# A change to a kernel

A Trainium2 kernel in raw Bass. Each change is traced through the code before it is run; then its result is given, and at the end why.

## The inputs

From the reference program:

~~~python
D_MODEL = 1024
BATCH = 1
SEQ = 2048
DEPTH = 2
DEC_BATCH = 8
DEC_SEQ = 4
PAST_LEN = 4096
PAGE_SIZE = 128
HEAD_DIM = 128
H_A = 4
H_B = 4
H_C = 4
H_D = 4
W_A = H_A * HEAD_DIM
W_B = H_B * HEAD_DIM
W_C = H_C * HEAD_DIM
W_D = H_D * HEAD_DIM
CONV_W = 4
CHUNK = 64
Q_BLOCK = 128
D_BRANCHES = ((128, 1), (512, 4), (2048, 16))
D_WIN_MAX = 2048
RET_DECAY_EXP0 = 5.0
ALIBI_MAX_BIAS = 8.0
FORGET_BIAS_INIT = 3.0
EPS = 1e-6
N_EVEN = (DEPTH + 1) // 2
N_ODD = DEPTH // 2
EVEN_SPLITS = (W_A, W_A, W_A, W_A, H_A, H_A, W_B, W_B, W_B, W_B)
ODD_SPLITS = (W_C, W_C, W_C, W_C, H_C, W_D, W_D, W_D, W_D)
EVEN_IN = 4 * W_A + 2 * H_A + 4 * W_B
ODD_IN = 4 * W_C + H_C + 4 * W_D
kernel_name = 'hybrid_deltanet_retention_fox_dilated_step'
F32 = jnp.float32
~~~

The reference program's inputs, by name, type and shape:

~~~text
x_prompt: float32 [1, 2048, 1024]
x_sample: float32 [8, 4, 1024]
cache_fox_k: float32 [320, 1, 128, 4, 128]
cache_fox_v: float32 [320, 1, 128, 4, 128]
cache_fox_logf: float32 [320, 1, 128, 4]
page_table: int32 [8, 32]
cache_win_k: float32 [1, 8, 2048, 4, 128]
cache_win_v: float32 [1, 8, 2048, 4, 128]
state_delta: float32 [1, 8, 4, 128, 128]
state_delta_conv: float32 [1, 8, 3, 1536]
state_ret: float32 [1, 8, 4, 128, 128]
norm_even: float32 [1, 1024]
w_in_even: float32 [1, 1024, 4104]
conv_w: float32 [1, 4, 1536]
a_log: float32 [1, 4]
dt_bias: float32 [1, 4]
a_norm: float32 [1, 128]
b_norm: float32 [1, 512]
w_out_even: float32 [1, 1024, 1024]
norm_odd: float32 [1, 1024]
w_in_odd: float32 [1, 1024, 4100]
c_q_norm: float32 [1, 128]
c_k_norm: float32 [1, 128]
f_bias: float32 [1, 4]
d_q_norm: float32 [1, 128]
d_k_norm: float32 [1, 128]
w_out_odd: float32 [1, 1024, 1024]
~~~

## The kernel

This version passes the check below. Parts that the changes do not touch are left out, as marked.

~~~python
from contextlib import ExitStack
import numpy as np
import concourse.bass as bass
from concourse import mybir
from concourse.alu_op_type import AluOpType as ALU
F32 = mybir.dt.float32
I32 = mybir.dt.int32
ACT = mybir.ActivationFunctionType
X = mybir.AxisListType.X
P = 128
D_MODEL = 1024
KT = D_MODEL // P
T = 2048
TILES = T // P
B = 8
# ... lines 16 to 18 left out
CH = 416
NC = NT // CH
H = 4
# ... lines 22 to 34 left out
def shape_constants():
# ... lines 36 to 74 left out
    names, cols, at = {}, [], 0
# ... lines 76 to 92 left out
    ret = np.zeros((H, P, RET), f)
# ... lines 94 to 108 left out
RET = 324
# ... lines 110 to 113 left out
def repeat(ap, axis, n):
    ap = ap.unsqueeze(axis)
    shape = list(ap.shape)
    shape[axis] = n
    return ap.broadcast_to(shape)
def clear(nc, sems):
    with nc.Block() as block:
        @block.gpsimd
        def _(pool):
            for s in sems[0::5]:
                pool.sem_clear(s)
        @block.vector
        def _(dve):
            for s in sems[1::5]:
                dve.sem_clear(s)
        @block.scalar
        def _(act):
            for s in sems[2::5]:
                act.sem_clear(s)
        @block.sync
        def _(sp):
            for s in sems[3::5]:
                sp.sem_clear(s)
        @block.tensor
        def _(pe):
            for s in sems[4::5]:
                pe.sem_clear(s)
class Chip:
    pass
def opening(nc, k, io):
    with ExitStack() as c:
        sem = lambda n: c.enter_context(nc.semaphore(n))
        sbuf = lambda n, s: c.enter_context(nc.sbuf_tensor(n, s, F32))[:]
        SLOTS = 6
        held = lambda n: k.held.enter_context(nc.semaphore(n))
        x_loaded = [(held if i % 2 else sem)(f"x_loaded{i}") for i in range(SLOTS)]
# ... lines 150 to 153 left out
        s = {n: sem(n) for n in names}
# ... lines 155 to 198 left out
        def _(pool):
# ... lines 200 to 203 left out
            wv = io.w_in_even[0].rearrange("(k p) c -> p k c", p=P)
            pool.dma_start(gw[:, :, 0:2 * H], wv[:, :, 2048:2056]).then_inc(s["gw_loaded"], 16)
            pool.dma_start(k.g_even, io.norm_even[0].rearrange("(k p) -> p k", p=P)).then_inc(s["gw_loaded"], 16)
# ... lines 207 to 212 left out
            pool.wait_ge(s["w_scaled"], 1)
# ... lines 214 to 259 left out
        def _(dve):
# ... lines 261 to 264 left out
            for t in range(TILES + 1):
# ... lines 266 to 272 left out
                if t == 10:
                    dve.wait_ge(s["gw_loaded"], 64)
                    dve.tensor_tensor(gw, gw, repeat(k.g_even, 2, 32), ALU.mult).then_inc(s["gw_scaled"], 1)
# ... lines 276 to 278 left out
            dve.tensor_tensor(diag, repeat(k.c("ident"), 1, TILES + 1), repeat(rcol, 2, P), ALU.mult).then_inc(s["diag_made"], 1)
# ... lines 280 to 287 left out
            dve.tensor_tensor(z, logit[:, H:, :], repeat(heads[:, 1, :], 2, TILES + 1), ALU.add).then_inc(s["logits"], 1)
            dve.wait_ge(s["spread"], 5)
            for n in range(2):
                dve.tensor_copy(k.rstd[:, n * 512:(n + 1) * 512], k.ps[n]).then_inc(s["rstd_kept"], 1)
            dve.tensor_copy(k.rstd[:, T:NT], k.ps[7][:, 0:TS]).then_inc(s["rstd_kept"], 1)
# ... lines 293 to 307 left out
        def _(act):
# ... lines 309 to 325 left out
            for n in range(2, 4):
                act.copy(k.rstd[:, n * 512:(n + 1) * 512], k.ps[n]).then_inc(s["rstd_kept"], 1)
# ... lines 328 to 334 left out
    clear(nc, x_loaded + list(s.values()))
def head_weights(k, io, branch, col, w_loaded, w_scaled):
    layer = 0 if branch in EVEN_OFF else 1
    wv = (io.w_in_even if layer == 0 else io.w_in_odd)[0].rearrange("(k p) c -> p k c", p=P)
    offs = (EVEN_OFF if layer == 0 else ODD_OFF)[branch]
    gain = k.g_even if layer == 0 else k.g_odd
    def sync(sp):
        for m in range(4):
            sp.dma_start(k.w[:, :, m * P:(m + 1) * P], wv[:, :, bass.ds(col + offs[m], P)]).then_inc(w_loaded, 16)
    def gpsimd(pool):
        pool.wait_ge(w_loaded, 64)
        pool.tensor_tensor(k.w[:, :, :], k.w[:, :, :], repeat(gain, 2, 4 * P), ALU.mult).then_inc(w_scaled, 1)
        pool.wait_ge(w_scaled, 1)
    return sync, gpsimd
PROJ = 4 * NC
SUMS = 2
def feature_sums(pe, k, src):
    for n in range(NC):
        last = pe.matmul(k.ps[SUMS + n][:, 0:CH], k.c("ones"), src[:, n * CH:(n + 1) * CH], start=True, stop=True)
    return last
def silu_gate(act, k, taken, done, before):
    for n in range(NC):
        act.wait_ge(taken, before + 3 * NC + n + 1)
        act.activation(k.qkvz[:, 3, n * CH:(n + 1) * CH], k.qkvz[:, 3, n * CH:(n + 1) * CH], ACT.Silu).then_inc(done, 1)
class Order:
    def __init__(self, eng, sem):
        self.eng, self.sem, self.n = eng, sem, 0
    def after(self, ins):
        ins.then_inc(self.sem, 1)
        self.n += 1
        self.eng.wait_ge(self.sem, self.n)
def next_weights(branch, u):
# ... lines 367 to 382 stand in the diff
        pe.wait_ge(s["proj_taken"], PROJ * u + at - 1)
    for j in range(KT):
        last = pe.matmul(k.ps[banks[at % 2]][:, 0:CH], k.w[:, j, m * P:(m + 1) * P],
                         k.xT[:, j, n * CH:(n + 1) * CH], start=(j == 0), stop=(j == KT - 1))
    last.then_inc(s["proj_ready"], 1)
def take_projection(dve, k, s, u, at, dst, banks=(0, 1)):
    m, n = divmod(at, NC)
    dve.wait_ge(s["proj_ready"], PROJ * u + at + 1)
    for out, a, b in dst(m, n):
        r = k.rstd[:, n * CH + a:n * CH + b]
        src = k.ps[banks[at % 2]][:, a:b]
        if len(out.shape) == 3:
            r = r.rearrange("p (x y) -> p x y", y=L)
            src = src.rearrange("p (x y) -> p x y", y=L)
        last = dve.tensor_tensor(out, src, r, ALU.mult)
    last.then_inc(s["proj_taken"], 1)
def heads_A(nc, k, io):
    with ExitStack() as c:
        sbuf = lambda n, s: c.enter_context(nc.sbuf_tensor(n, s, F32))[:]
        sem = lambda n: c.enter_context(nc.semaphore(n))
# ... lines 403 to 409 left out
        parts = (slice(0, EARLY * CH), slice(EARLY * CH, NT))
        post = (more.rearrange("p m n -> p (m n)")[:, 0:EARLY * CH], raw[:, 1, EARLY * CH:NT])
        Kt, Vb, XT, QK, WK = [(kept[:, i, :], more[:, 3 + i, :]) for i in range(4)] + [(more[:, 7, :], sbuf("wk", [P, G * P]))]
        hcol = sbuf("hcol", [P, 4, 17])
        S = sbuf("S", [P, 2, P])
# ... lines 415 to 421 left out
        Q = k.qkvz
        def place_projection(m, n):
            if m == 3:
                return [(Q[:, 3, n * CH:(n + 1) * CH], 0, CH)]
            if n < NC - 1:
                return [(raw[:, m, 3 + n * CH:3 + (n + 1) * CH], 0, CH)]
            return [(raw[:, m, 3 + n * CH:3 + T], 0, T - n * CH),
                    (raw[:, m, 3 + T:].rearrange("p (b r) -> p b r", r=7)[:, :, 3:7], T - n * CH, CH)]
# ... lines 430 to 435 left out
        s = {n: sem(n) for n in names}
        block = c.enter_context(nc.Block())
        PER = {"g_loaded": 16, "s_loaded": 16, "conv_done": 3, "conv_kept": 3, "conv_turned": 3, "conv_out": 1, "silu_done": 3, "sq_done": 2,
# ... lines 439 to 443 left out
        base = lambda u, n: PER[n] * u
        u_bank, s_bank, o_bank = k.ps[0][:, 0:P], k.ps[0][:, P:2 * P], k.ps[1][:, 0:P]
        FIRST, SECOND, SUM = range(3)
        place = lambda n, h2: (k.ps[2 + 2 * h2][:, 0:2 * P], k.ps[3 + 2 * h2][:, 2 * P:4 * P], k.ps[3 + 2 * h2][:, 0:2 * P])[n]
# ... lines 448 to 475 left out
        def _(pe):
            used = used_s = 0
            for h in range(H):
# ... lines 479 to 483 left out
                for at in range(PROJ):
                    if at == 0 and h:
                        pe.wait_ge(s["w_scaled"], h)
# ... lines 487 to 497 left out
                def recur(step):
# ... lines 499 to 510 left out
                    else:
                        pe.wait_ge(s["u_kept"], base(h, "u_kept") + tile + 1)
                        pe.matmul(s_bank, Kt[f][:, sl], u, start=True, stop=True).then_inc(s["s_made"], 1)
                        pe.matmul(o_bank, u, QK[f][:, sl], start=False, stop=True).then_inc(s["o_made"], 1)
                def early_sums(chunks):
                    pe.wait_ge(s["post_sq"], base(h, "post_sq") + 1)
                    for n in chunks:
                        if n >= 2:
                            pe.wait_ge(s["post_ln"], base(h, "post_ln") + n - 1)
                        pe.matmul(k.ps[4 + n % 2][:, 0:CH], k.c("ones"), post[0][:, n * CH:(n + 1) * CH], start=True, stop=True).then_inc(s["post_ss"], 1)
# ... lines 521 to 610 left out
                last.then_inc(s["o_made"], 1)
# ... lines 612 to 621 left out
        def _(dve):
            d = Order(dve, s["dve_order"])
            seen = 0
            for h in range(H):
# ... lines 626 to 659 left out
                def norm(m):
                    dve.wait_ge(s["root_done"], base(h, "root_done") + m + 1)
                    dve.scalar_tensor_tensor(Q[:, m, :], Q[:, m, :], SCALE if m == 0 else 1.0, squares[m], ALU.mult, ALU.mult).then_inc(s["normed"], 1)
# ... lines 663 to 682 left out
                def finish(i):
                    dve.wait_ge(s["post_root"], base(h, "post_root") + i + 1)
                    out = O[:, parts[i]]
                    d.after(dve.scalar_tensor_tensor(out, out, k.vec[:, 0:1], post[i], ALU.mult, ALU.mult))
                    dve.wait_ge(s["gate_done"], base(h, "gate_done") + NC)
                    dve.tensor_tensor(out, out, Q[:, 3, parts[i]], ALU.mult).then_inc(s["post_ready"], 1)
# ... lines 689 to 696 left out
                for gi, (t0, ng, w) in enumerate(groups):
# ... lines 698 to 739 left out
                    def take(todo):
                        nonlocal seen, step
                        for h2, half in enumerate(halves):
                            seen += 1
                            dve.wait_ge(s["product"], seen)
                            for fn in todo:
                                last = fn(h2, half)
                            last.then_inc(s["operand"], 1)
                        if step < last_step:
                            next_state(step)
                            step += 1
# ... lines 751 to 789 left out
                dve.wait_ge(s["o_made"], base(h, "o_made") + TILES + 1)
# ... lines 791 to 799 left out
        def _(act):
            made = 0
            for h in range(H):
                for m in range(2):
                    act.wait_ge(s["conv_done"], base(h, "conv_done") + m + 1)
                    act.activation(Q[:, m, :], Q[:, m, :], ACT.Silu).then_inc(s["silu_done"], 1)
                    act.wait_ge(s["silu_done"], base(h, "silu_done") + m + 1)
                    act.activation(squares[m], Q[:, m, :], ACT.Square).then_inc(s["sq_done"], 1)
                    act.wait_ge(s["ss_done"], base(h, "ss_done") + m + 1)
                    for n in range(NC):
                        act.activation(squares[m][:, n * CH:(n + 1) * CH], k.ps[SUMS + n][:, 0:CH], ACT.Ln, bias=k.eps).then_inc(s["ln_done"], 1)
# ... lines 811 to 818 left out
                act.activation(Q[:, 2, :], Q[:, 2, :], ACT.Silu).then_inc(s["silu_done"], 1)
                silu_gate(act, k, s["proj_taken"], s["gate_done"], PROJ * h)
                def log_sums(chunks):
                    for n in chunks:
# ... lines 823 to 825 left out
                        act.activation(post[i][:, at:at + CH], k.ps[4 + n % 2][:, 0:CH], ACT.Ln, bias=k.eps, scale=1.0 / P).then_inc(s["post_ln"], 1)
# ... lines 827 to 829 left out
                def copy_product(dst, scale=1.0):
                    nonlocal made
                    for h2 in range(2):
                        made += 1
                        act.wait_ge(s["product"], made)
                        act.activation(dst[:, h2 * 2 * P:(h2 + 1) * 2 * P], place(FIRST, h2), ACT.Copy, scale=scale).then_inc(s["operand_s"], 1)
# ... lines 836 to 838 left out
                def keep_o(tile):
                    act.wait_ge(s["o_made"], base(h, "o_made") + tile + 1)
# ... lines 841 to 847 left out
                for gi, (t0, ng, w) in enumerate(groups):
# ... lines 849 to 856 left out
                    if w != P:
                        act.wait_ge(s["matrices_used"], base(h, "matrices_used") + 1)
                        act.wait_ge(s["o_kept"], base(h, "o_kept") + -(-EARLY * CH // P))
                        act.activation(post[0], O[:, parts[0]], ACT.Square).then_inc(s["post_sq"], 1)
                    else:
# ... lines 862 to 864 left out
                        for dst in (None, N2, N4, N, None, NTr, None, NTr, None, NTr, None):
                            if dst is None:
# ... lines 867 to 886 left out
                act.wait_ge(s["o_made"], base(h, "o_made") + TILES + 1)
# ... lines 888 to 891 left out
                log_sums(range(EARLY, NC))
                root(1, NC)
                made += 4
    clear(nc, list(s.values()))
def heads_B(nc, k, io):
# ... lines 897 to 903 stand in the diff
        vm = sbuf("vm", [TS, B, P])
# ... lines 905 to 918 stand in the diff
        EARLY, NORM_AT = 3, 11
        PBANK = (4, 5)
        parts = (slice(0, EARLY * CH), slice(EARLY * CH, NT))
        norm_bank = lambda n: k.ps[5 if n < EARLY else n - EARLY + 2][:, 0:CH]
        chunk = lambda n: slice(n * CH, (n + 1) * CH)
        @block.sync
        def _(sp):
            def store_output(u):
# ... lines 927 to 943 stand in the diff
                sp.dma_start(io.out_ret_sample[0, :, u].rearrange("b k v -> k b v"), R0).then_inc(s["stored_b"], 16)
            store_output(H - 1)
            sp.wait_ge(s["stored_b"], base(H, "stored_b"))
# ... lines 947 to 953 stand in the diff
                t0, ng, w = groups[gi]
                hs = [slice(i * P, (i + 1) * P) for i in range(ng)]
                tok = [slice(t0 + i * w, t0 + (i + 1) * w) for i in range(ng)]
                if gi:
                    pe.wait_ge(s["tiles_b"], base(u, "tiles_b") + gi)
                for i in range(ng):
                    pe.transpose(k.ps[2][0:w, hs[i]], Q[:, 1, tok[i]], k.c("ident"))
                    pe.transpose(k.ps[3][0:w, hs[i]], Q[:, 2, tok[i]], k.c("ident"))
                    last = pe.matmul(k.ps[4][0:w, i * w:(i + 1) * w], Q[:, 1, tok[i]], Q[:, 0, tok[i]], start=True, stop=True)
                last.then_inc(s["turned_b"], 1)
            def mean(u, n):
                pe.wait_ge(s["o_kept_b"], base(u, "o_kept_b") + (TILES + 1 if n >= EARLY else -(-(n + 1) * CH // P)))
                if 0 < n < EARLY:
                    pe.wait_ge(s["centred"], base(u, "centred") + n)
                pe.matmul(norm_bank(n), k.c("ones"), O[:, chunk(n)], start=True, stop=True).then_inc(s["mean_made"], 1)
            def variance(u, n):
                pe.wait_ge(s["squared_b"], base(u, "squared_b") + n + 1)
                if n < EARLY:
                    pe.wait_ge(s["centred"], base(u, "centred") + EARLY)
# ... lines 973 to 988 stand in the diff
                for tile in range(TILES):
                    gi, i = divmod(tile, G)
                    Ktl, V, PT = [buf[:, gi % 2, j, i * P:(i + 1) * P] for j in range(3)]
                    if i == 0:
                        pe.wait_ge(s["tiles_b"], base(u, "tiles_b") + gi + 1)
                    if tile >= 2:
                        pe.wait_ge(s["r_kept"], base(u, "r_kept") + tile - 1)
                    elif u and tile == 0:
                        pe.wait_ge(s["rn_kept"], base(u, "rn_kept"))
                    pe.matmul(k.ps[tile % 2][:, 0:P], Ktl, V, start=True, stop=True).then_inc(s["r_made"], 1)
# ... lines 999 to 1010 stand in the diff
                        variance(u, step - EARLY)
                Ktl, V, PT = [buf[:, (len(groups) - 1) % 2, j, :] for j in range(3)]
                pe.wait_ge(s["tiles_b"], base(u, "tiles_b") + len(groups))
                pe.wait_ge(s["r0_loaded"], base(u, "r0_loaded") + 16)
                pe.wait_ge(s["o_kept_b"], base(u, "o_kept_b") + TILES)
                pe.wait_ge(s["r_kept"], base(u, "r_kept") + TILES)
# ... lines 1017 to 1020 left out
                last.then_inc(s["o_made"], 1)
# ... lines 1022 to 1025 left out
                for n in range(TILES - NORM_AT - EARLY, EARLY):
                    variance(u, n)
            for n in range(EARLY, NC):
                mean(H - 1, n)
            for n in range(EARLY, NC):
                variance(H - 1, n)
# ... lines 1032 to 1039 stand in the diff
                        dve.wait_ge(s["o_made"], base(u, "o_made") + (gi - 1) * G)
                    dve.tensor_copy(V, k.ps[3])
                    dve.tensor_scalar(Ktl, k.ps[2], ret[:, 256:257], None, ALU.mult)
                    dve.tensor_tensor(PT.rearrange("p (g n) -> p g n", g=G), k.ps[4].rearrange("p (g n) -> p g n", g=G),
                                      repeat(ret[:, 0:P], 1, G), ALU.mult).then_inc(s["tiles_b"], 1)
                else:
                    dve.wait_ge(s["o_made"], base(u, "o_made") + (gi - 1) * G)
                    d.after(dve.tensor_copy(V[0:TS, 0:P], k.ps[3][0:TS, 0:P]))
                    dve.tensor_tensor(vm, repeat(V[0:TS, 0:P], 1, B), repeat(k.c("s_rows")[0:TS, :], 2, P), ALU.mult)
                    dve.tensor_scalar(Ktl[0:TS, 0:P], k.ps[2][0:TS, 0:P], ret[0:TS, 322:323], None, ALU.mult)
                    dve.tensor_tensor(PT[0:TS, 0:TS], k.ps[4][0:TS, 0:TS], ret[0:TS, 258:290], ALU.mult).then_inc(s["tiles_b"], 1)
            def centre(u, n):
                dve.wait_ge(s["mean_made"], base(u, "mean_made") + n + 1)
                dve.scalar_tensor_tensor(O[:, chunk(n)], norm_bank(n), -1.0 / P, O[:, chunk(n)], ALU.mult, ALU.add).then_inc(s["centred"], 1)
            def finish(u, i):
                out = O[:, parts[i]]
                dve.wait_ge(s["root_b"], base(u, "root_b") + i + 1)
                d.after(dve.scalar_tensor_tensor(out, out, k.b_norm[:, u:u + 1], sq[:, parts[i]], ALU.mult, ALU.mult))
# ... lines 1058 to 1073 stand in the diff
                if u:
                    dve.wait_ge(s["stored_b"], base(u, "stored_b"))
                dve.memset(R[:, 0, :], 0.0)
                keep_group(u, 0)
                for tile in range(TILES):
                    gi, i = divmod(tile, G)
                    dve.wait_ge(s["r_made"], base(u, "r_made") + tile + 1)
                    if tile >= 1:
                        dve.wait_ge(s["o_made"], base(u, "o_made") + tile)
                        dve.wait_ge(s["r_kept"], base(u, "r_kept") + tile)
                    dve.scalar_tensor_tensor(R[:, (tile + 1) % 2, :], R[:, tile % 2, :], ret[:, 257:258], k.ps[tile % 2][:, 0:P],
# ... lines 1085 to 1090 stand in the diff
                for half in range(2):
                    last = dve.scalar_tensor_tensor(R0[:, 4 * half:4 * half + 4, :], R0[:, 4 * half:4 * half + 4, :], ret[:, 323:324],
                                                    k.ps[half].rearrange("p (b v) -> p b v", b=4), ALU.mult, ALU.add)
                last.then_inc(s["rn_kept"], 1)
            for n in range(EARLY, NC):
                centre(H - 1, n)
            for i in range(2):
                finish(H - 1, i)
        @block.scalar
        def _(act):
# ... lines 1101 to 1109 left out
            for u in range(H):
# ... lines 1111 to 1114 left out
                silu_gate(act, k, s["proj_taken"], s["gate_b"], PROJ * u)
                if u:
                    act.wait_ge(s["stored_b"], base(u, "stored_b"))
                for tile in range(TILES + 1):
                    n = P if tile < TILES else TS
                    act.wait_ge(s["o_made"], base(u, "o_made") + tile + 1)
                    act.copy(O[:, tile * P:tile * P + n], k.ps[6 + tile % 2][:, 0:n]).then_inc(s["o_kept_b"], 1)
# ... lines 1122 to 1125 left out
                        log_variance(u, step - EARLY)
                for n in range(TILES - NORM_AT - EARLY, EARLY):
                    log_variance(u, n)
                root(u, 0, EARLY)
                for n in range(EARLY, NC):
                    square(u, n)
# ... lines 1132 to 1138 stand in the diff
        wout = c.enter_context(nc.sbuf_tensor(f"wout{layer}", [P, KT, D_MODEL], F32))[:]
        o = k.big[:, 0:2 * KT * CH].rearrange("p (s k n) -> p s k n", s=2, k=KT)
        wo_loaded, o_loaded = [sem(f"wo_loaded{m}") for m in range(KT)], [sem("o_loaded0"), sem("o_loaded1")]
        w_loaded, w_scaled = sem("w_loaded_next"), sem("w_scaled_next")
        load_weights, scale_weights = head_weights(k, io, "C", 0, w_loaded, w_scaled)
        y_made, y_added = sem("y_made"), sem("y_added")
        sq_made, sq_added, sq_summed, logged = sem("sq_made"), sem("sq_added"), sem("sq_summed"), sem("logged")
        if layer == 0:
            sq, total = [c.enter_context(nc.sbuf_tensor(n, [P, w, CH], F32))[:] for n, w in (("osq", 2), ("ototal", NC))]
# ... lines 1148 to 1150 left out
        def _(sp):
            for m in range(KT):
                sp.dma_start(wout[:, :, m * P:(m + 1) * P], w.rearrange("(k p) n -> p k n", p=P)[:, :, m * P:(m + 1) * P]).then_inc(wo_loaded[m], 16)
            if layer == 0:
                load_weights(sp)
        @block.gpsimd
        def _(pool):
            if layer == 0:
                scale_weights(pool)
        @block.tensor
        def _(pe):
            def sum_squares(n):
# ... lines 1163 to 1165 left out
                pe.matmul(k.ps[4 + n % 2][:, 0:CH], k.c("ones"), total[:, n, :], start=True, stop=True).then_inc(sq_summed, 1)
            for n in range(NC):
                pe.wait_ge(o_loaded[n % 2], 16 * (n // 2 + 1))
                for m in range(KT):
# ... lines 1170 to 1174 left out
                    for j in range(KT):
                        last = pe.matmul(k.ps[at % 4][:, 0:CH], wout[:, j, m * P:(m + 1) * P], o[:, n % 2, j, :],
# ... lines 1177 to 1183 left out
        def _(dve):
            def add_square(at):
                n, m = divmod(at, KT)
# ... lines 1187 to 1192 left out
            for n in range(NC):
                for m in range(KT):
# ... lines 1195 to 1197 left out
                    dve.tensor_tensor(x, x, k.ps[at % 4][:, 0:CH], ALU.add).then_inc(y_added, 1)
# ... lines 1199 to 1203 left out
        def _(act):
            def log_sums(n):
                act.wait_ge(sq_summed, n + 1)
                act.activation(total[:, n, :], k.ps[4 + n % 2][:, 0:CH], ACT.Ln, bias=k.eps, scale=1.0 / D_MODEL).then_inc(logged, 1)
            for n in range(2):
                act.dma_start(o[:, n], io.scr_o[:, :, n * CH:(n + 1) * CH].rearrange("k p n -> p k n")).then_inc(o_loaded[n], 16)
            for n in range(NC):
                for m in range(KT):
                    at = n * KT + m
                    if layer == 0:
# ... lines 1214 to 1216 left out
                        act.activation(sq[:, at % 2, :], k.xT[:, m, n * CH:(n + 1) * CH], ACT.Square).then_inc(sq_made, 1)
                        if n and m == 4:
                            log_sums(n - 1)
                if n + 2 < NC:
                    act.wait_ge(y_made, (n + 1) * KT)
                    act.dma_start(o[:, n % 2], io.scr_o[:, :, (n + 2) * CH:(n + 3) * CH].rearrange("k p n -> p k n")).then_inc(o_loaded[n % 2], 16)
            if layer == 0:
                log_sums(NC - 1)
                act.wait_ge(logged, NC)
                act.activation(k.rstd, total.rearrange("p n c -> p (n c)"), ACT.Exp, scale=-0.5).then_inc(logged, 1)
    clear(nc, [*wo_loaded, *o_loaded, y_made, y_added, w_loaded, w_scaled, sq_made, sq_added, sq_summed, logged])
def odd_heads(nc, k, io):
    with ExitStack() as c:
        sbuf = lambda n, s: c.enter_context(nc.sbuf_tensor(n, s, F32))[:]
        sem = lambda n: c.enter_context(nc.semaphore(n))
# ... lines 1232 to 1243 left out
        Q = k.qkvz
# ... lines 1245 to 1249 left out
        s = {n: sem(n) for n in names}
        block = c.enter_context(nc.Block())
        HEADS = [(branch, h) for branch in "CD" for h in range(H)]
        def weights(u):
            branch, h = HEADS[u]
            wv = io.w_in_odd[0].rearrange("(k p) c -> p k c", p=P)
# ... lines 1256 to 1261 left out
        before = lambda u: sum(len(p) for p in pairs[:u])
# ... lines 1263 to 1271 left out
        bank = lambda u, i, ch: ch if HEADS[u][0] == "C" else 2 * (i % 2) + ch
# ... lines 1273 to 1280 left out
        PBANK = (1, 7)
        @block.sync
        def _(sp):
# ... lines 1284 to 1290 left out
            for u, (branch, h) in enumerate(HEADS):
# ... lines 1292 to 1300 left out
                sp.wait_ge(s["proj_ready"], PROJ * (u + 1))
                if u + 1 < len(HEADS):
                    for m, src in enumerate(weights(u + 1)):
                        sp.dma_start(k.w[:, :, m * P:(m + 1) * P], src).then_inc(s["w_loaded"], 16)
# ... lines 1305 to 1323 left out
        def _(pool):
            for u in range(1, len(HEADS)):
                pool.wait_ge(s["w_loaded"], 64 * u)
                pool.tensor_tensor(k.w[:, :, :], k.w[:, :, :], repeat(k.g_odd, 2, 4 * P), ALU.mult).then_inc(s["w_scaled"], 1)
        @block.tensor
        def _(pe):
# ... lines 1330 to 1344 left out
            def project(u, at):
                m, n = divmod(at, NC)
                m = ORDER[m]
                if at == 0 and u:
                    pe.wait_ge(s["w_scaled"], u)
                    pe.wait_ge(s["o_done"], TILES * u - 1)
                if at == 1 and u:
                    pe.wait_ge(s["o_done"], TILES * u)
                if at >= 2:
                    pe.wait_ge(s["proj_taken"], PROJ * u + at - 1)
                for j in range(KT):
                    last = pe.matmul(k.ps[PBANK[at % 2]][:, 0:CH], k.w[:, j, m * P:(m + 1) * P],
                                     k.xT[:, j, n * CH:(n + 1) * CH], start=(j == 0), stop=(j == KT - 1))
                last.then_inc(s["proj_ready"], 1)
            def turn_kv(u, g):
# ... lines 1360 to 1362 left out
                pe.wait_ge(s["proj_taken"], PROJ * u + min(3 * NC + g + 2, PROJ))
# ... lines 1364 to 1406 left out
            def values(u, i, ch, jj):
                if HEADS[u][0] == "C":
                    return vtok[:, G * ch + jj, :]
                ab, r = divmod(i, 4)
                if ch == 0:
                    return vtok[:, 4 * ab + jj, :]
                if jj == ab:
                    return vtok[:, 4 * ab - 1, :]
                return Q[:, 2, 512 * jj + r * P:512 * jj + (r + 1) * P]
            def weigh(u, i, ch):
# ... lines 1417 to 1425 left out
                if final:
                    last.then_inc(s["o_made"], 1)
# ... lines 1428 to 1469 left out
        def _(dve):
            d = Order(dve, s["order"])
            dve.wait_ge(s["fw_loaded"], 16)
            dve.tensor_tensor(fw[:, :, :], fw[:, :, :], repeat(k.g_odd, 2, H), ALU.mult).then_inc(s["fw_scaled"], 1)
# ... lines 1474 to 1480 left out
            dve.tensor_tensor(rows[:, T:NT], k.ps[3][0:H, 0:TS], k.rstd[0:H, T:NT], ALU.mult).then_inc(s["f_taken"], 1)
# ... lines 1482 to 1494 left out
            def take(u, at):
                m, n = divmod(at, NC)
                dve.wait_ge(s["proj_ready"], PROJ * u + at + 1)
                dve.tensor_tensor(Q[:, ORDER[m], n * CH:(n + 1) * CH], k.ps[PBANK[at % 2]][:, 0:CH], k.rstd[:, n * CH:(n + 1) * CH],
                                  ALU.mult).then_inc(s["proj_taken"], 1)
            def keep_kv(u, g):
# ... lines 1501 to 1507 left out
                if HEADS[u][0] == "D" and g < 3:
                    dve.wait_ge(s["vs_turned"], 3 * (u - H) + g + 1)
                    dve.tensor_copy(Q[:, 2, 512 * g:512 * (g + 1)], k.ps[4]).then_inc(s["vs_kept"], 1)
# ... lines 1511 to 1518 left out
            def soften(u, i, ch):
                j, n = G * ch, tiles_of[u][i][ch] * P
                dve.wait_ge(s["scores_made"], before(u) + first(u, i) + ch + 1)
                if i >= 3 and ch == 0:
                    dve.wait_ge(s["o_made"], TILES * u + i - 2)
# ... lines 1524 to 1535 left out
            for u in range(len(HEADS)):
                fox = HEADS[u][0] == "C"
                for at in range(PROJ):
# ... lines 1539 to 1541 left out
                    if at in (NC + 4, 2 * NC + 4):
                        m = at // NC - 1
                        gain = (qgain[:, 0:1] if fox else qgain[:, 1:2]) if m == 0 else (k.vec[:, 2:3] if fox else k.vec[:, 4:5])
# ... lines 1545 to 1547 left out
                        dve.scalar_tensor_tensor(Q[:, m, :], Q[:, m, :], gain, squares[m], ALU.mult, ALU.mult).then_inc(s["normed"], 1)
# ... lines 1549 to 1557 left out
                for i in range(TILES + 1):
                    for step in range(steps(u, i) if i < TILES else 3):
# ... lines 1560 to 1566 left out
                        if step == 0 and i:
# ... lines 1568 to 1570 left out
                            dve.wait_ge(s["o_made"], TILES * u + i)
# ... lines 1572 to 1584 left out
        def _(act):
# ... lines 1586 to 1596 left out
            for u in range(len(HEADS)):
                for m in range(2):
                    act.wait_ge(s["proj_taken"], PROJ * u + (m + 1) * NC)
# ... lines 1600 to 1603 left out
                    act.activation(squares[m], Q[:, m, :], ACT.Square).then_inc(s["sq_done"], 1)
                    act.wait_ge(s["ss_done"], 2 * u + m + 1)
                    for n in range(NC):
                        act.activation(squares[m][:, n * CH:(n + 1) * CH], k.ps[SUMS + n][:, 0:CH], ACT.Ln, bias=k.eps, scale=1.0 / P).then_inc(s["ln_done"], 1)
                    act.wait_ge(s["ln_done"], 2 * NC * u + (m + 1) * NC)
                    act.activation(squares[m], squares[m], ACT.Exp, scale=-0.5).then_inc(s["root_done"], 1)
                for n in range(NC):
                    act.wait_ge(s["proj_taken"], PROJ * u + 2 * NC + n + 1)
                    act.activation(Q[:, 3, n * CH:(n + 1) * CH], Q[:, 3, n * CH:(n + 1) * CH], ACT.Silu).then_inc(s["gate_done"], 1)
# ... lines 1613 to 1646 left out
def finish(nc, k, io, scr_x):
    with ExitStack() as c:
        sbuf = lambda n, s: c.enter_context(nc.sbuf_tensor(n, s, F32))[:]
        sem = lambda n: c.enter_context(nc.semaphore(n))
# ... lines 1651 to 1674 left out
        w_loaded, y_stored = [sem(f"wo_loaded{i}") for i in range(4)], [sem(f"y_stored{i}") for i in range(2)]
# ... lines 1676 to 1694 left out
        def values(eng, at):
            b, i = divmod(at, ITEMS)
            if i < NPG:
                page = page_of(k, eng, b, i)
            if at >= VRING:
                eng.wait_ge(s["v_used"], at - VRING + 1)
            elif at == 0:
                eng.wait_ge(s["fbias_made"], 2)
                eng.wait_ge(s["x_stored"], 16)
            src = vf[bass.ds(page, 1)].rearrange("o t c -> (o t) c") if i < NPG else window_tile(vw, b, i - NPG)
            eng.dma_start(vring[:, at % VRING, :], src).then_inc(v_loaded[at % VRING], 16)
# ... lines 1706 to 1721 left out
        def _(pool):
# ... lines 1723 to 1725 left out
            def load_weights(half):
                for i in range(4):
                    m = 4 * half + i
                    if half:
                        pool.wait_ge(s["y_made"], 12 + i + 1)
                    pool.dma_start(wout[:, i], w_rows[:, :, m * P:(m + 1) * P]).then_inc(w_loaded[i], 16)
# ... lines 1732 to 1764 left out
        def _(pe):
# ... lines 1766 to 1844 left out
            def project(b, p):
                unit, j = divmod(p, KT)
                if p == 0:
                    pe.wait_ge(s["o_loaded"], 16 * (b + 1))
                    if b >= 6:
                        pe.wait_ge(s["y_taken"], 8 * (b - 5))
                if j == 0:
                    pe.wait_ge(w_loaded[unit], 16 * (b // 4 + 1))
                    if 4 * b + unit:
                        pe.wait_ge(s["y_added"], 4 * b + unit)
                last = pe.matmul(k.ps[7], wout[:, unit, j, :], o[:, j, :], start=(j == 0), stop=(j == KT - 1))
                if j == KT - 1:
                    last.then_inc(s["y_made"], 1)
# ... lines 1858 to 2084 left out
def build(nc, io, const_names, stop=99):
    with ExitStack() as c:
# ... lines 2087 to 2090 left out
        k.xT, k.rstd = sb("xT", [P, KT, NT]), sb("rstd", [P, NT])
# ... lines 2092 to 2099 left out
        k.g_even, k.g_odd, k.b_norm = sb("g_even", [P, KT]), sb("g_odd", [P, KT]), sb("b_norm", [P, H])
# ... lines 2101 to 2104 left out
        k.ps = [k.ps4[:, i * 512:(i + 1) * 512] for i in range(4)]
        k.ps += [c.enter_context(nc.psum_tensor(f"ps{i}", [P, 512], F32))[:] for i in range(4, 8)]
        with nc.semaphore("windows_shifted") as windows_shifted:
# ... lines 2108 to 2128 left out
            if stop > 6:
                finish(nc, k, io, nc.dram_tensor("scr_x", (TS, D_MODEL), F32).ap())
# ... lines 2131 to 2154 left out
        self.c_ret = t["c_ret"]
# ... lines 2156 to 2217 left out
    io, arrays, names = declare(nc, inputs)
# ... lines 2219 to 2221 left out
~~~

## The check

Each version is built for the chip and then run in the instruction-level simulator with its race detector on. The run must end, and the outputs must be finite and agree with the reference within bounds. A version can fail by a data race, a semaphore race, a deadlock, NaN or inf, wrong values, a read of memory that it has not written, or a refusal by the build. The simulator fills memory that was never written with NaN and refuses most reads of bytes that still belong to an earlier tile.

## Change 1, to the kernel above

~~~diff
--- before.py
+++ after.py
@@ -367,16 +367,17 @@
     if u + 1 < H:
         return branch, u + 1
     return {"A": ("B", 0), "B": ("C", 0)}[branch]
-def load_weights(sp, k, io, head, loaded):
+def load_weights(sp, k, io, head, loaded, w=None):
     branch, h = head
     even = branch in EVEN_OFF
     wv = (io.w_in_even if even else io.w_in_odd)[0].rearrange("(k p) c -> p k c", p=P)
     for m in range(4):
         at = (EVEN_OFF if even else ODD_OFF)[branch][m] + h * P
-        sp.dma_start(k.w[:, :, m * P:(m + 1) * P], wv[:, :, at:at + P]).then_inc(loaded, 16)
-def scale_weights(pool, k, gain, u, loaded, scaled):
+        sp.dma_start((k.w if w is None else w)[:, :, m * P:(m + 1) * P], wv[:, :, at:at + P]).then_inc(loaded, 16)
+def scale_weights(pool, k, gain, u, loaded, scaled, w=None):
+    w = k.w if w is None else w
     pool.wait_ge(loaded, 64 * (u + 1))
-    pool.tensor_tensor(k.w[:, :, :], k.w[:, :, :], repeat(gain, 2, 4 * P), ALU.mult).then_inc(scaled, 1)
+    pool.tensor_tensor(w[:, :, :], w[:, :, :], repeat(gain, 2, 4 * P), ALU.mult).then_inc(scaled, 1)
 def project(pe, k, s, u, at, banks=(0, 1)):
     m, n = divmod(at, NC)
     if at >= 2:
@@ -897,7 +898,8 @@
     with ExitStack() as c:
         sbuf = lambda n, s: c.enter_context(nc.sbuf_tensor(n, s, F32))[:]
         sem = lambda n: c.enter_context(nc.semaphore(n))
-        ret = sbuf("ret", [P, RET])
+        tables = sbuf("ret", [P, 2, RET])
+        wb = [k.w, sbuf("w_other", [P, KT, 4 * P])]
         buf = sbuf("retbuf", [P, 2, 3, G * P])
         R = sbuf("R", [P, 2, P])
         R0 = sbuf("R0", [P, B, P])
@@ -905,14 +907,20 @@
         sq, O = sbuf("sqB", [P, NT]), sbuf("OB", [P, NT])
         Q = k.qkvz
         qd = k.qd
-        place = lambda m, n: [(Q[:, m, n * CH:(n + 1) * CH], 0, CH)]
-        names = ["ret_loaded", "r0_loaded", "qd_ready", "turned_b", "tiles_b", "o_made", "r_made", "r_kept", "o_kept_b",
+        EARLY_UNITS = [(0, 0), (1, 0), (2, 0), (0, 1), (1, 1)]
+        FIRST_TILE = 1
+        ALL = [(m, n) for m in range(4) for n in range(NC)]
+        units = [ALL] + [EARLY_UNITS + [x for x in ALL if x not in EARLY_UNITS]] * (H - 1)
+        ahead = lambda u: len(EARLY_UNITS) if u else 0
+        unit_bank = lambda u, at: 5 if at < ahead(u) else PBANK[(at - ahead(u)) % 2]
+        table_loaded = [sem("ret_loaded0"), sem("ret_loaded1")]
+        names = ["r0_loaded", "qd_ready", "turned_b", "tiles_b", "o_made", "r_made", "r_kept", "o_kept_b",
                  "rn_made", "rn_kept", "gate_b", "mean_made", "centred", "squared_b", "var_made", "logged_b", "root_b", "post_b",
                  "stored_b", "order_b", "w_loaded", "w_scaled", "proj_ready", "proj_taken"]
         s = {n: sem(n) for n in names}
         block = c.enter_context(nc.Block())
         groups = [(g * G * P, G, P) for g in range(TILES // G)] + [(T, 1, TS)]
-        PER = {"ret_loaded": 16, "r0_loaded": 16, "qd_ready": 1, "turned_b": 5, "tiles_b": 5, "o_made": TILES + 1, "r_made": TILES,
+        PER = {"r0_loaded": 16, "qd_ready": 1, "turned_b": 5, "tiles_b": 5, "o_made": TILES + 1, "r_made": TILES,
                "r_kept": TILES, "o_kept_b": TILES + 1, "rn_made": 1, "rn_kept": 1, "gate_b": NC, "mean_made": NC, "centred": NC,
                "squared_b": NC, "var_made": NC, "logged_b": NC, "root_b": 2, "post_b": 2, "stored_b": 64, "proj_ready": PROJ, "proj_taken": PROJ}
         base = lambda u, n: PER[n] * u
@@ -927,17 +935,19 @@
                 for i in range(2):
                     sp.wait_ge(s["post_b"], base(u, "post_b") + i + 1)
                     sp.dma_start(io.scr_o[u + H][:, parts[i]], O[:, parts[i]]).then_inc(s["stored_b"], 16)
+            sp.dma_start(tables[:, 0, :], io.c_ret[0]).then_inc(table_loaded[0], 16)
             for u in range(H):
                 if u:
                     sp.wait_ge(s["rn_kept"], base(u, "rn_kept"))
-                sp.dma_start(ret, io.c_ret[u]).then_inc(s["ret_loaded"], 16)
+                if u + 1 < H:
+                    sp.dma_start(tables[:, (u + 1) % 2, :], io.c_ret[u + 1]).then_inc(table_loaded[(u + 1) % 2], 16)
+                    if u:
+                        sp.wait_ge(s["proj_ready"], base(u, "proj_ready"))
+                    load_weights(sp, k, io, next_weights("B", u), s["w_loaded"], wb[(u + 1) % 2])
                 if u:
                     store_output(u - 1)
                     sp.wait_ge(s["stored_b"], base(u, "stored_b"))
                 sp.dma_start(R0, io.state_ret[0, :, u].rearrange("b k v -> k b v")).then_inc(s["r0_loaded"], 16)
-                sp.wait_ge(s["proj_ready"], base(u + 1, "proj_ready"))
-                if u + 1 < H:
-                    load_weights(sp, k, io, next_weights("B", u), s["w_loaded"])
                 sp.wait_ge(s["r_kept"], base(u, "r_kept") + TILES)
                 sp.dma_start(io.out_ret_prompt[0, 0, u], R[:, TILES % 2, :]).then_inc(s["stored_b"], 16)
                 sp.wait_ge(s["rn_kept"], base(u, "rn_kept") + 1)
@@ -947,7 +957,7 @@
         @block.gpsimd
         def _(pool):
             for u in range(H - 1):
-                scale_weights(pool, k, k.g_even, u, s["w_loaded"], s["w_scaled"])
+                scale_weights(pool, k, k.g_even, u, s["w_loaded"], s["w_scaled"], wb[(u + 1) % 2])
         @block.tensor
         def _(pe):
             def prepare(u, gi):
@@ -973,16 +983,32 @@
                 if 0 < n < EARLY:
                     pe.wait_ge(s["logged_b"], base(u, "logged_b") + n)
                 pe.matmul(norm_bank(n), k.c("ones"), sq[:, chunk(n)], start=True, stop=True).then_inc(s["var_made"], 1)
+            def unit(u, at, js):
+                m, n = units[u][at]
+                for j in js:
+                    last = pe.matmul(k.ps[unit_bank(u, at)][:, 0:CH], wb[u % 2][:, j, m * P:(m + 1) * P],
+                                     k.xT[:, j, n * CH:(n + 1) * CH], start=(j == 0), stop=(j == KT - 1))
+                if j == KT - 1:
+                    last.then_inc(s["proj_ready"], 1)
+            def early_unit(u, tile):
+                at, half = divmod(tile - FIRST_TILE, 2)
+                if u < H and 0 <= at < ahead(u):
+                    if at == 0 and half == 0:
+                        pe.wait_ge(s["w_scaled"], u)
+                    if at and half == 0:
+                        pe.wait_ge(s["proj_taken"], base(u, "proj_taken") + at)
+                    unit(u, at, range(4 * half, 4 * half + 4))
             for u in range(H):
-                for at in range(PROJ):
-                    if at == 0 and u:
-                        pe.wait_ge(s["w_scaled"], u)
-                    if at == 1 and u:
+                for at in range(ahead(u), PROJ):
+                    step = at - ahead(u)
+                    if step == 1 and u:
                         pe.wait_ge(s["logged_b"], base(u - 1, "logged_b") + EARLY)
-                    project(pe, k, s, u, at, PBANK)
-                    if u and at in (0, 1):
+                    if step >= 2:
+                        pe.wait_ge(s["proj_taken"], base(u, "proj_taken") + at - 1)
+                    unit(u, at, range(KT))
+                    if u and step in (0, 1):
                         for n in range(EARLY, NC):
-                            (mean, variance)[at](u - 1, n)
+                            (mean, variance)[step](u - 1, n)
                 pe.wait_ge(s["qd_ready"], base(u, "qd_ready") + 1)
                 pe.wait_ge(s["proj_taken"], base(u + 1, "proj_taken"))
                 prepare(u, 0)
@@ -999,12 +1025,15 @@
                     if tile >= 2:
                         pe.wait_ge(s["o_kept_b"], base(u, "o_kept_b") + tile - 1)
                     pe.matmul(k.ps[6 + tile % 2][:, 0:P], V, PT, start=True, stop=False)
+                    early_unit(u + 1, tile)
                     if tile:
                         pe.wait_ge(s["r_kept"], base(u, "r_kept") + tile)
                     pe.matmul(k.ps[6 + tile % 2][:, 0:P], R[:, tile % 2, :], qd[:, tile * P:(tile + 1) * P], start=False, stop=True).then_inc(s["o_made"], 1)
                     if i == 1:
                         prepare(u, gi + 1)
                     step = tile - NORM_AT
+                    if step == 0 and u + 1 < H:
+                        pe.wait_ge(s["proj_taken"], base(u + 1, "proj_taken") + ahead(u + 1))
                     if 0 <= step < EARLY:
                         mean(u, step)
                     if step >= EARLY:
@@ -1032,8 +1061,14 @@
         @block.vector
         def _(dve):
             d = Order(dve, s["order_b"])
+            def take(u, at):
+                m, n = units[u][at]
+                dve.wait_ge(s["proj_ready"], base(u, "proj_ready") + at + 1)
+                dve.tensor_tensor(Q[:, m, n * CH:(n + 1) * CH], k.ps[unit_bank(u, at)][:, 0:CH], k.rstd[:, n * CH:(n + 1) * CH],
+                                  ALU.mult).then_inc(s["proj_taken"], 1)
             def keep_group(u, gi):
                 Ktl, V, PT = [buf[:, gi % 2, i, :] for i in range(3)]
+                ret = tables[:, u % 2, :]
                 dve.wait_ge(s["turned_b"], base(u, "turned_b") + gi + 1)
                 if gi < len(groups) - 1:
                     if gi >= 2:
@@ -1058,16 +1093,19 @@
                 dve.wait_ge(s["gate_b"], base(u, "gate_b") + NC)
                 dve.tensor_tensor(out, out, Q[:, 3, parts[i]], ALU.mult).then_inc(s["post_b"], 1)
             for u in range(H):
-                for at in range(PROJ):
-                    take_projection(dve, k, s, u, at, place, PBANK)
-                    if u and at == 0:
+                ret = tables[:, u % 2, :]
+                queries_in = 1 + max(at for at in range(PROJ) if units[u][at][0] == 0)
+                for at in range(ahead(u), PROJ):
+                    take(u, at)
+                    step = at - ahead(u)
+                    if u and step == 0:
                         for n in range(EARLY, NC):
                             centre(u - 1, n)
-                    if u and at in (1, 3):
-                        finish(u - 1, at // 2)
-                    if at == NC:
-                        dve.wait_ge(s["proj_taken"], base(u, "proj_taken") + NC)
-                        dve.wait_ge(s["ret_loaded"], base(u, "ret_loaded") + 16)
+                    if u and step in (1, 3):
+                        finish(u - 1, step // 2)
+                    if at == queries_in:
+                        dve.wait_ge(s["proj_taken"], base(u, "proj_taken") + queries_in)
+                        dve.wait_ge(table_loaded[u % 2], 16 * (u // 2 + 1))
                         dve.tensor_tensor(qd[:, 0:T].rearrange("p (t n) -> p t n", n=P), Q[:, 0, 0:T].rearrange("p (t n) -> p t n", n=P),
                                           repeat(ret[:, P:2 * P], 1, TILES), ALU.mult)
                         dve.tensor_tensor(qd[:, T:NT], Q[:, 0, T:NT], ret[:, 290:322], ALU.mult).then_inc(s["qd_ready"], 1)
@@ -1085,6 +1123,9 @@
                                              ALU.mult, ALU.add).then_inc(s["r_kept"], 1)
                     if i == 1:
                         keep_group(u, gi + 1)
+                    at, half = divmod(tile - FIRST_TILE, 2)
+                    if u + 1 < H and half and at < ahead(u + 1):
+                        take(u + 1, at)
                     if 0 <= tile - NORM_AT < EARLY:
                         centre(u, tile - NORM_AT)
                 dve.wait_ge(s["rn_made"], base(u, "rn_made") + 1)
@@ -1132,7 +1173,7 @@
                 for n in range(EARLY, NC):
                     log_variance(u, n)
                 root(u, 1, NC)
-    clear(nc, list(s.values()))
+    clear(nc, table_loaded + list(s.values()))
 def output_projection(nc, k, io, layer):
     with ExitStack() as c:
         sem = lambda n: c.enter_context(nc.semaphore(f"{n}_{layer}"))
~~~

### Trace

1. Hunks in order.
- `load_weights` and `scale_weights` gain an optional `w`, defaulting to `k.w`.
- `ret` becomes `tables` [P, 2, RET], and `wb = [k.w, w_other]` appears.
- `units`, `ahead` and `unit_bank` are added, and `ret_loaded` splits into two `table_loaded` semaphores.
- The SP queue loads tables and weights one head ahead.
- The Pool scales `wb[(u + 1) % 2]`.
- PE gets `unit` and `early_unit`: five units of head u+1 run in half-units inside head u's tiles 1 to 10, in bank 5.
- DVE gets `take`, five of them early, and `queries_in` moves the qd step.
- The clear list gains the new semaphores.

2. Constants. NT = 2080, CH = 416, NC = 5, PROJ = 20, TILES = 16. `turned_b` is 5 per head, so G = 4. Early units are at = 0..4: tiles (1,2), (3,4), (5,6), (7,8), (9,10). `take(u + 1, at)` falls on DVE tiles 2, 4, 6, 8, 10.

3. Space. `w_other` adds 8 * 512 * 4 = 16384 bytes and the second table 1296. Printed heads_B tensors come to about 57 KB. With xT 66560, rstd 8320, k.w 16384, and qkvz plus qd of 41600 if each row is NT long, the sum is about 190 KB against about 213 KB (208 KiB usable, by the Trainium skill's SBUF page). The constants' width is left out, so the total cannot be formed exactly; roughly 22 KB remain for them.

4. Does the weight load overwrite weights still being read? Iteration u loads `wb[(u + 1) % 2]`, last read by head u-1.
- u = 0: `w_other`, no earlier reader inside this block.
- u = 1: k.w, read by head 0; the wait is `proj_ready` >= 20, all of head 0.
- u = 2: `w_other`, read by head 1; the wait is 40.

`proj_ready` rises only on PE and in issue order. Early units of head u come after all of head u-1's units, so 20u cannot be met by the wrong ones. The wait closes it.

5. Can `w_loaded` mix two loads? Scaling waits for 64*(u+1). Load 1 is issued after `rn_kept` >= 1, the end of head 0. Head 0's tile 1 on PE waited `w_scaled` >= 1, hence 64 on `w_loaded`. Load 0 has landed before load 1 starts, and likewise afterwards. `early_unit(u + 1, ...)` waits `w_scaled` at its own head index: head 1 waits 1, head 3 waits 3, and the Pool runs three scalings. Head 0's weights arrive in k.w from the preceding block, as `next_weights` returns ("B", 0); that path is untouched.

6. Tables. Head 0 waits 16 on sem 0, head 1 16 on sem 1, head 2 32 on sem 0, head 3 32 on sem 1, from `16 * (u // 2 + 1)`. The load of table u+1 replaces table u-1 after `rn_kept` >= u, which is incremented by the last DVE reader of table u-1, the R0 update. No two loads of one semaphore fly together. `ret` is rebound both in `keep_group` and in the DVE loop. Any use in left-out ACT or PE lines cannot be seen; the printed uses are all on DVE.

7. Does an early take overwrite Q that head u still needs? Rows 0, 1, 2 of chunk 0 are tokens 0..415; rows 0 and 1 of chunk 1 are tokens 416..831. Readers are `prepare(u, 0)` (tokens 0..511), `prepare(u, 1)` (512..1023) and the qd multiply.
- Chunk 0 is first written at DVE tile 2. `keep_group(u, 0)` before the loop waited `turned_b` +1, and PE issued that group only after `qd_ready`, so the qd read is done too.
- Chunk 1 is first written at tile 8. `keep_group(u, 1)` at tile 1 waited `turned_b` +2.
- Groups 2 to 4 start at token 1024.

Row 3, which `finish` and the gate read, is not in EARLY_UNITS. The ordering holds with margin.

8. Bank 5. Before tile 1 PE waited `proj_taken` for all of head u, so projection reads are over. Head u-1's early variance reads ended at `logged_b` + EARLY, waited at step 1. Between the two halves of a unit PE writes banks 0, 6/7, and 2, 3, 4 in `prepare`. None is bank 5, so the open group (start at j = 0, stop at j = 7) keeps its `has_written` bits, which the Trainium skill's PSUM page says a start clears per bank. The open o group in bank 6 or 7 is likewise undisturbed. Unit at = 1..4 waits `proj_taken` base + at before reuse.

At tile 11, `mean(u, 0)` needs bank 5: the added wait for base(u+1) + 5 covers the take at tile 10.

9. Head u+1's remaining units. Step 0 uses bank 4, last read by `keep_group(u, 4)`; PE waited `tiles_b` for all five groups. Step 1 uses bank 5 after `logged_b`. Step s >= 2 waits base + at - 1, meaning unit at-2, same bank, is taken. `mean`/`variance` for n = 3, 4 use banks 2 and 3 as before. `prepare(u + 1, 0)` writes those banks only after all 20 takes, the last of which follows `finish(u, 1)` on DVE and thus `root_b`.

10. Does the new coupling deadlock? PE tile 1: r matmul, half-unit 0 (needs only SP and Pool), o, `prepare(u, 1)`. DVE tile 1 then passes `keep_group`. PE tile 2: r_made 3, second half, `proj_ready`, then waits `r_kept` 2, given at DVE tile 1. DVE tile 2: `r_made` 3, `o_made` 2, update, take 0. PE tile 3 waits take 0, then proceeds. Middle, PE tile 5: needs take 1 from DVE tile 4, which needs PE tile 4's second half, issued earlier. Last, tile 11 needs take 4 from DVE tile 10. Each wait points backward. At head 1, the weights for head 2 are issued on SP before `store_output(0)`, so SP is not held by `post_b` first.

11. Counts by position. For u > 0 the order is five early units, (0,2), (0,3), (0,4), (1,2).., and row 3 at positions 15..19. `silu_gate` waits 3*NC + n + 1 = 16..20, which matches. `queries_in` is 5 for u = 0 and 1 + 7 = 8 after; at at = 8 DVE waits `proj_taken` + 8, covering every row-0 unit. The qd overwrite follows `rn_made` of the previous head on DVE, as before.

12. Operands and clearing. Matmuls take SBUF inputs and write 416 fp32 columns, within a bank; takes read one PSUM and one SBUF input on DVE; the Pool touches SBUF only. `PBANK` is bound before `unit_bank` is called. Both table semaphores are cleared.

13. Weighing. The riskiest new access is the early take into Q while head u is live; `keep_group`'s wait on `turned_b` closes it. Bank 5's handover is closed by the tile 11 wait. What remains open is the exact SBUF total and possible uses of `ret` in unprinted lines. The forecast is a pass.

Verdict before the run: it passes the check (chance of passing: 85 in 100).

### Result

The version failed with a data race.

~~~text
PsumBankConflict: PSUM bank conflict (core 0): DVE READ(ps5) and the earlier PE WRITE(ps5) both use PSUM bank 5, partitions 0-31, and nothing orders them: the earlier instruction is PE instruction #2998 and engine DVE is only synchronized with PE instructions through #2990.
Prior Instruction I-7898 :  PE Matmult out=[dt.float32@ps5_set:[[512, 128], [1, 416]]] in=[dt.float32@xT_set+6240:[[16640, 128], [1, 416]], dt.float32@w_other_set+1536:[[4096, 128], [1, 128]]] start_tensor_calc=False stop_tensor_calc=False tile_size=(128, 128) tile_position=(0, 0) 
Current Instruction I-9247 : DVE TensorTensor wait:S[proj_ready]>=20 out=[dt.float32@big_set+7904:[[14496, 128], [1, 416]]] in=[dt.float32@ps5_set:[[512, 128], [1, 416]], dt.float32@rstd_set+1664:[[2080, 128], [1, 416]]] op=AluOpType.mult  update:S[proj_taken]++1
~~~

## Trying a fix

The message has DVE reading `ps5` into `big_set+7904` behind `proj_ready` >= 20, after the PE write of j = 3, chunk 0, from `w_other`, which is head 1's first early unit. Head 0's own unit 19 has the same destination and count, but PE waits for its take before tile 1. The read is instead `take(1, -1)`. At tile 0, `divmod(tile - FIRST_TILE, 2)` is (-1, 1), so `half` is true and -1 < 5. Then `units[1][-1]` is (3, 4), `unit_bank` gives 5 and the wait is 20 - 1 + 1. The added DVE line `if u + 1 < H and half and at < ahead(u + 1):` set it off. This extra take also raises `proj_taken` once per head. A repair must bar negative `at`; `early_unit` already does with `0 <= at`.

~~~diff
--- before.py
+++ after.py
@@ -1125,5 +1125,5 @@
                         keep_group(u, gi + 1)
                     at, half = divmod(tile - FIRST_TILE, 2)
-                    if u + 1 < H and half and at < ahead(u + 1):
+                    if u + 1 < H and half and 0 <= at < ahead(u + 1):
                         take(u + 1, at)
                     if 0 <= tile - NORM_AT < EARLY:
~~~

With the lower bound, DVE takes exactly five early units, at tiles 2, 4, 6, 8 and 10, matching the five that PE makes. Tile 0 no longer reads bank 5 or overwrites gate chunk 4, and `proj_taken` again rises 20 per head, so every later threshold means what it says. No space or semaphore is added. The remaining risk is a second fault behind the first, in the reuse of Q, the tables or bank 5; the printed waits cover these, so a pass is likely. Chance of passing: 91 in 100.

The patched version passed the check.

The run confirms that the lower bound removes the fault and that no second one stood behind it in the check; the patched version was not run on a chip. It cures the fault, adds no wait and gives up nothing, since all five early units stay. One correction: the extra take raises `proj_taken` not "once per head", because `if u + 1 < H` limits it to heads 0 to 2.

## Why change 1 failed

The rule that decides is that accesses by two engines to one PSUM bank and quadrant need an order. The PSUM page of the Trainium skill says the same and reports collisions on trn2, so a chip is exposed whenever the two overlap. Before the change DVE took units only in the projection loop, and PE's wait for `base(u + 1, "proj_taken")` put the tile loop's matmuls after all of those takes. The stray call also rewrote the gate chunk of `Q[:, 3, ...]` with no order against `silu_gate`, which the message did not report.

The trace in hindsight. Step 2 went wrong: "`take(u + 1, at)` falls on DVE tiles 2, 4, 6, 8, 10." It assumed that the DVE condition had the lower bound that PE has in `0 <= at < ahead(u)`. The diff prints both; evaluating tile 0 by hand shows a sixth take. Step 10 began DVE at tile 1 and so passed over it again.

Step 1's "five of them early" has the same miscount. Later closures fell with it. Step 7 is right that row 3 is not in EARLY_UNITS, but its conclusion "The ordering holds with margin" is false, since row 3 is written at tile 0. Step 8's handovers of bank 5 from the takes are false: with one extra `proj_taken`, base + 5 is reached by the take at tile 8, so tile 11's wait no longer covers the one at tile 10. Step 11's gate counts 16..20 no longer mean those units, because the counter runs ahead by one more for each of heads 0 to 2. In heads 1 to 3 the same lead undoes step 9, where base + at - 1 no longer means that unit at-2 is taken and `prepare` no longer follows all 20 takes, and step 11's `proj_taken` + 8, which no longer covers every row-0 unit. Step 10's "PE tile 3 waits take 0", its like claims for tiles 5 and 11, and step 13's "Bank 5's handover is closed by the tile 11 wait" are false for the same reason. Step 13's claim that the `turned_b` wait closes the early take into Q fails for the stray take, which writes row 3. In the patched version these counts hold again.

To carry over. When a change staggers work over a loop with `divmod(tile - FIRST_TILE, 2)`, evaluate the guard on each engine at trips before the start: Python floors -1 to (-1, 1), and an index of -1 silently selects the last unit.
